# A change to a kernel

A Trainium2 kernel in Tile. Each change is traced through the code before it is run; then its result is given, and at the end why.

## The reference

~~~python
import math
import jax, jax.numpy as jnp
from jax import lax
import numpy as np
D_MODEL = 1024
BATCH = 1
SEQ = 1024
DEPTH = 1
N_ATT_HEADS = 4
ATT_DK = 64
ATT_DV = 2 * ATT_DK
ATT_QK_W = N_ATT_HEADS * 2 * ATT_DK
ATT_V_W = N_ATT_HEADS * ATT_DV
Q_BLOCK = 128
CHUNK = 128
SGU_GROUPS = 4
SGU_GROUP_DIM = 128
SGU_W = SGU_GROUPS * SGU_GROUP_DIM
IN_W = 2 * ATT_QK_W + ATT_V_W + 2 * SGU_W
BRANCH_W = ATT_V_W + SGU_W
N_EXPERTS = 16
CAP_FACTOR = 2
D_FF_EXPERT = 2048
EPS = 1e-6
kernel_name = "hybrid_diffattn_sgu_ec_moe_encoder"
def rms_norm(x, g):
    xf = x.astype(jnp.float32)
    y = xf * lax.rsqrt(jnp.mean(xf * xf, axis=-1, keepdims=True) + EPS)
    return (y * g.astype(jnp.float32)).astype(x.dtype)
def layer_norm(x, g, b):
    xf = x.astype(jnp.float32)
    mu = jnp.mean(xf, axis=-1, keepdims=True)
    xc = xf - mu
    y = xc * lax.rsqrt(jnp.mean(xc * xc, axis=-1, keepdims=True) + EPS)
    return (y * g.astype(jnp.float32) + b.astype(jnp.float32)).astype(x.dtype)
def alibi_slopes(n_heads):
    return jnp.array([2.0 ** (-8.0 * (i + 1) / n_heads) for i in range(n_heads)], dtype=jnp.float32)
def diff_attention(q, k, v, lam, slopes):
    B, S = q.shape[0], q.shape[1]
    nb = S // Q_BLOCK
    q = q * (ATT_DK ** -0.5)
    qb = q.reshape(B, nb, Q_BLOCK, N_ATT_HEADS, 2, ATT_DK).transpose(1, 0, 3, 4, 2, 5)
    kt = k.transpose(0, 2, 3, 1, 4)
    vt = v.transpose(0, 2, 1, 3)
    kpos = jnp.arange(S, dtype=jnp.float32)
    def block(args):
        qblk, start = args
        qpos = start + jnp.arange(Q_BLOCK, dtype=jnp.float32)
        bias = -slopes[:, None, None, None] * jnp.abs(qpos[:, None] - kpos[None, :])
        s = jnp.einsum('bhcqd,bhckd->bhcqk', qblk, kt).astype(jnp.float32) + bias
        p = jax.nn.softmax(s, axis=-1)
        a = p[:, :, 0] - lam * p[:, :, 1]
        return jnp.einsum('bhqk,bhkd->bhqd', a.astype(vt.dtype), vt)
    starts = jnp.arange(nb, dtype=jnp.float32) * Q_BLOCK
    o = lax.map(block, (qb, starts))
    return o.transpose(1, 0, 3, 2, 4).reshape(B, S, N_ATT_HEADS, ATT_DV)
def spatial_gating(u, s, ln_g, ln_b, w_s, b_s):
    B, S, _ = s.shape
    s = layer_norm(s, ln_g, ln_b)
    sc = s.reshape(B, S // CHUNK, CHUNK, SGU_GROUPS, SGU_GROUP_DIM)
    z = jnp.einsum('gts,bcsgd->bctgd', w_s, sc) + b_s.T[None, None, :, :, None]
    return u * z.reshape(B, S, SGU_W)
def expert_choice_ffn(h, w_router, w_gate, w_up, w_down):
    B, S, D = h.shape
    cap = CAP_FACTOR * S // N_EXPERTS
    logits = jnp.einsum('bsd,de->bse', h, w_router).astype(jnp.float32)
    aff = jax.nn.softmax(logits, axis=-1)
    g, idx = lax.top_k(aff.transpose(0, 2, 1), cap)
    xs = jax.vmap(lambda hb, ib: hb[ib])(h, idx)
    a = jnp.einsum('becd,edf->becf', xs, w_gate)
    u = jnp.einsum('becd,edf->becf', xs, w_up)
    y = jnp.einsum('becf,efd->becd', jax.nn.silu(a) * u, w_down)
    y = y * g[..., None].astype(y.dtype)
    return jax.vmap(lambda yb, ib: jnp.zeros((S, D), yb.dtype).at[ib.reshape(-1)].add(yb.reshape(-1, D)))(y, idx)
def setup_inputs(seed: int = 0) -> dict:
    key = jax.random.key(seed)
    ks = jax.random.split(key, 24)
    f32 = jnp.float32
    L, D = DEPTH, D_MODEL
    nrm = lambda k, shape, scale: jax.random.normal(k, shape, f32) * scale
    return {
        "x": jax.random.normal(ks[0], (BATCH, SEQ, D), f32),
        "norm_mix_g": 1.0 + nrm(ks[1], (L, D), 0.02),
        "w_in": nrm(ks[2], (L, D, IN_W), D ** -0.5),
        "w_gate": nrm(ks[3], (L, D, 2 * D), D ** -0.5),
        "b_gate": nrm(ks[4], (L, 2 * D), 0.02),
        "lam_q1": nrm(ks[5], (L, ATT_DK), 0.1),
        "lam_k1": nrm(ks[6], (L, ATT_DK), 0.1),
        "lam_q2": nrm(ks[7], (L, ATT_DK), 0.1),
        "lam_k2": nrm(ks[8], (L, ATT_DK), 0.1),
        "subln_g": 1.0 + nrm(ks[9], (L, ATT_DV), 0.02),
        "sgu_ln_g": 1.0 + nrm(ks[10], (L, SGU_W), 0.02),
        "sgu_ln_b": nrm(ks[11], (L, SGU_W), 0.02),
        "sgu_w": nrm(ks[12], (L, SGU_GROUPS, CHUNK, CHUNK), CHUNK ** -0.5),
        "sgu_b": 1.0 + nrm(ks[13], (L, SGU_GROUPS, CHUNK), 0.02),
        "w_branch": nrm(ks[14], (L, BRANCH_W, D), (BRANCH_W // 2) ** -0.5),
        "w_out": nrm(ks[15], (L, D, D), D ** -0.5),
        "norm_ffn_g": 1.0 + nrm(ks[16], (L, D), 0.02),
        "w_router": nrm(ks[17], (L, D, N_EXPERTS), D ** -0.5),
        "w_e_gate": nrm(ks[18], (L, N_EXPERTS, D, D_FF_EXPERT), D ** -0.5),
        "w_e_up": nrm(ks[19], (L, N_EXPERTS, D, D_FF_EXPERT), D ** -0.5),
        "w_e_down": nrm(ks[20], (L, N_EXPERTS, D_FF_EXPERT, D), D_FF_EXPERT ** -0.5),
        "final_norm_g": 1.0 + nrm(ks[21], (D,), 0.02),
    }
def reference(x, norm_mix_g, w_in, w_gate, b_gate, lam_q1, lam_k1, lam_q2, lam_k2, subln_g,
              sgu_ln_g, sgu_ln_b, sgu_w, sgu_b, w_branch, w_out, norm_ffn_g, w_router,
              w_e_gate, w_e_up, w_e_down, final_norm_g):
    B, S, D = x.shape
    slopes = alibi_slopes(N_ATT_HEADS)
    for l in range(DEPTH):
        h = rms_norm(x, norm_mix_g[l])
        proj = jnp.einsum('bsd,dn->bsn', h, w_in[l])
        o1 = ATT_QK_W
        o2 = o1 + ATT_QK_W
        o3 = o2 + ATT_V_W
        o4 = o3 + SGU_W
        q = proj[..., :o1].reshape(B, S, N_ATT_HEADS, 2, ATT_DK)
        k = proj[..., o1:o2].reshape(B, S, N_ATT_HEADS, 2, ATT_DK)
        v = proj[..., o2:o3].reshape(B, S, N_ATT_HEADS, ATT_DV)
        g_sgu = jax.nn.gelu(proj[..., o3:], approximate=False)
        u, s = g_sgu[..., :SGU_W], g_sgu[..., SGU_W:]
        lambda_init = 0.8 - 0.6 * math.exp(-0.3 * l)
        lam = (jnp.exp(jnp.sum(lam_q1[l].astype(jnp.float32) * lam_k1[l].astype(jnp.float32)))
               - jnp.exp(jnp.sum(lam_q2[l].astype(jnp.float32) * lam_k2[l].astype(jnp.float32)))
               + lambda_init)
        att = diff_attention(q, k, v, lam, slopes)
        att = (rms_norm(att, subln_g[l]) * (1.0 - lambda_init)).reshape(B, S, ATT_V_W)
        sgu = spatial_gating(u, s, sgu_ln_g[l], sgu_ln_b[l], sgu_w[l], sgu_b[l])
        gates = jax.nn.sigmoid(jnp.einsum('bsd,dn->bsn', h, w_gate[l]) + b_gate[l])
        y_att = jnp.einsum('bsc,cd->bsd', att, w_branch[l, :ATT_V_W])
        y_sgu = jnp.einsum('bsc,cd->bsd', sgu, w_branch[l, ATT_V_W:])
        mixed = gates[..., :D] * y_att + gates[..., D:] * y_sgu
        x = x + jnp.einsum('bsd,de->bse', mixed, w_out[l])
        h2 = rms_norm(x, norm_ffn_g[l])
        x = x + expert_choice_ffn(h2, w_router[l], w_e_gate[l], w_e_up[l], w_e_down[l])
    return rms_norm(x, final_norm_g)
_drawn_inputs = setup_inputs
def setup_inputs(seed=0):
    import zlib
    import numpy as np
    out = dict(_drawn_inputs(seed))
    spreads = {}
    factors = {'b_gate': 8.0,
     'lam_q1': 8.0,
     'lam_k2': 3.091,
     'subln_g': 5.011,
     'sgu_ln_g': 6.726,
     'sgu_ln_b': 7.367,
     'sgu_b': 7.644,
     'norm_ffn_g': 4.49,
     'final_norm_g': 2.749}
    for name, (base, spread) in spreads.items():
        noise = np.random.default_rng([zlib.crc32(name.encode()), seed]).standard_normal(out[name].shape)
        drawn = base * np.exp(spread * noise) if base else spread * noise
        out[name] = __import__('jax').numpy.asarray(drawn.astype(out[name].dtype))
    for name, factor in factors.items():
        out[name] = (out[name] * factor).astype(out[name].dtype)
    return out
~~~

## The kernel

This version passes the check below. Parts that the changes do not touch are left out, as marked.

~~~python
import math
from contextlib import ExitStack
import concourse.bass as bass
import concourse.tile as tile
from concourse import mybir
from concourse._compat import with_exitstack
F32 = mybir.dt.float32
F32R = mybir.dt.float32r
BF = mybir.dt.bfloat16
I32 = mybir.dt.int32
AF = mybir.ActivationFunctionType
OP = mybir.AluOpType
AX = mybir.AxisListType
S, D = 1024, 1024
H = 4
E, CAP = 16, 128
EPS = 1e-6
LAMBDA_INIT = 0.2
NSLOT = 32
NEXTRA = 16
POOLC = 768
GSA = (2,) * 10 + (3,) * 3 + (4,) * 3
MSA, ROOM, ROOM0, PF0, PF1, SA0 = 3, 36, 43, 9, 15, 1
WOS = (0, 0, 0, 0, 0, 1, 2, 3)
BGN, BG7, T1, T2, T3 = 4, 3, 2, 2, 4
LAG = 2
FILL = (5, 2, 1, 1) + (1, 0, 1, 0) * 7 + (1, 1, 1, 1, 1)
PU, PS_, PG, PV, PQK, PBS, PBA, PO = 0, 4, 8, 24, 28, 36, 40, 44
NPRE = 52
def slope(h):
    return 2.0 ** (-8.0 * (h + 1) / H)
def f32(ap):
    return ap.bitcast(F32)
@with_exitstack
def block_kernel(ctx, tc, x, wpre, wexp, cols, rows, sguw, out):
    nc = tc.nc
    ctx.enter_context(tc.manual_schedule())
    cst = ctx.enter_context(tc.tile_pool(name="cst", bufs=1))
    big = ctx.enter_context(tc.tile_pool(name="big", bufs=1))
    sml = ctx.enter_context(tc.tile_pool(name="sml", bufs=2))
    pre = ExitStack()
    prp = pre.enter_context(tc.tile_pool(name="prp", bufs=1))
    ext = ExitStack()
    extra = {"pool": ext.enter_context(tc.tile_pool(name="ext0", bufs=1))}
    psp = ctx.enter_context(tc.tile_pool(name="psp", bufs=1, space=bass.MemoryType.PSUM))
    drm = ctx.enter_context(tc.tile_pool(name="drm", bufs=1, space=bass.MemoryType.DRAM))
    def slot(shape, dt, name):
        return big.tile(shape, dt, name=name, tag="s", bufs=NSLOT)
    def slot2(shape, dt, name):
        return extra["pool"].tile(shape, dt, name=name, tag="s2", bufs=NEXTRA)
    def slot3(shape, dt, name):
        return extra["mid"].tile(shape, dt, name=name, tag="s3", bufs=8)
    def pbig(name, shape=(128, 1024)):
        return psp.tile(list(shape), F32, name=name, tag="P", bufs=3)
    def psml(name, shape=(128, 512)):
        return psp.tile(list(shape), F32, name=name, tag="t", bufs=2)
    mm = nc.tensor.matmul
    raw, hi, lo = {}, {}, {}
    state = {"load": 0, "split": 0, "live2": 0}
    where = {0: False, 1: False}
    NPIECE = NPRE + E * 48
    order, place = [], {}
    for j in range(E * 4 + 1):
        if j < E * 4:
            place["gu", j] = NPRE + len(order)
            order += [j * 12 + k for k in range(8)]
        if j > 0:
            place["down", j - 1] = NPRE + len(order)
            order += [(j - 1) * 12 + 8 + k for k in range(4)]
    def load(i):
        in2 = i >= NPRE and state["live2"] < NEXTRA
        state["live2"] += in2
        where[i] = in2
        t = (slot2 if in2 else slot3 if PBS < i < PBA else slot)([128, 1024], F32, "raw")
        src = wpre[i] if i < NPRE else wexp[order[i - NPRE]]
        nc.sync.dma_start(t, src)
        raw[i] = t
    def split(i):
        new = slot3 if PBS < i < PBA else slot
        h = new([128, 1024], F32R, "whi")
        l = new([128, 1024], F32R, "wlo")
        r = raw.pop(i)
        nc.scalar.activation(h, r, AF.Copy)
        nc.vector.tensor_sub(l, r, f32(h))
        hi[i], lo[i] = h, l
        state["live2"] -= where.pop(i)
    def advance(i, sa, ra, end=NPIECE):
        while state["load"] <= min(i + ra, end - 1):
            load(state["load"])
            state["load"] += 1
        while state["split"] <= min(i + sa, end - 1):
            split(state["split"])
            state["split"] += 1
    def stream(i, sa, room):
        while state["split"] <= min(i + sa, NPIECE - 1):
            if state["load"] == state["split"]:
                load(state["load"])
                state["load"] += 1
            split(state["split"])
            state["split"] += 1
        while state["load"] < NPIECE and state["load"] - state["split"] + 2 * (state["split"] - i) < room:
            load(state["load"])
            state["load"] += 1
    def take(i):
        return hi.pop(i), lo.pop(i)
    colt = cst.tile([128, 41 + 128], F32, name="colt")
    nc.gpsimd.dma_start(colt, cols)
    g_mix, b_gate, g_sub, g_ffn = colt[:, 0:8], colt[:, 8:24], colt[:, 24:25], colt[:, 25:33]
    g_fin = colt[:, 161:169]
    w_r = colt[:, 33:161].rearrange("p (k e) -> p k e", k=8)
    ramp = prp.tile([128, 128], F32, name="ramp")
    nc.gpsimd.iota(ramp, pattern=[[1, 128]], base=0, channel_multiplier=-1,
                   allow_small_or_imprecise_dtypes=True)
    ident = cst.tile([128, 128], F32, name="ident")
    nc.vector.tensor_scalar(ident, ramp, 0.0, None, op0=OP.is_equal)
    tri = cst.tile([128, 128], BF, name="tri")
    nc.vector.tensor_scalar(tri, ramp, 0.0, None, op0=OP.is_ge)
    ones_b = cst.tile([128, 128], BF, name="ones_b")
    nc.vector.memset(ones_b, 1.0)
    ones_f = cst.tile([128, 1], F32, name="ones_f")
    nc.vector.memset(ones_f, 1.0)
    slots_f = cst.tile([128, 128], F32, name="slots_f")
    nc.gpsimd.iota(slots_f, pattern=[[1, 128]], base=1, channel_multiplier=0,
                   allow_small_or_imprecise_dtypes=True)
    tabs = prp.tile([128, 1920], F32, name="tabs")
    nc.gpsimd.iota(tabs, pattern=[[1, 1920]], base=-896, channel_multiplier=-1,
                   allow_small_or_imprecise_dtypes=True)
    stat = cst.tile([128, 8, 8], F32, name="stat")
    acc_d = drm.tile([S, D], F32, name="acc_d")
    h2_d = drm.tile([S, D], F32, name="h2_d")
    gate_d = drm.tile([16, 128, 1024], F32, name="gate_d")
    stk_d = drm.tile([15, 128, 1024], F32R, name="stk_d")
    def bcast_row(t, lo_, n):
        nc.gpsimd.dma_start(t, bass.AP(tensor=rows.tensor, offset=rows.offset + lo_, ap=[[0, 128], [1, n]]))
    def rstd_of(dst, ssq, n, eng=None):
        nc.vector.tensor_scalar(dst, ssq, 1.0 / n, EPS, op0=OP.mult, op1=OP.add)
        nc.vector.reciprocal(dst, dst)
        nc.scalar.activation(dst, dst, AF.Sqrt)
    xt = []
    for t in range(8):
        v = slot([128, 1024], F32, "x")
        nc.sync.dma_start(v, x[t * 128:(t + 1) * 128, :])
        xt.append(v)
        if t == 3:
            load(0)
            load(1)
            state["load"] = 2
    hT = [(slot2([128, 1024], F32R, "hTh"), slot2([128, 1024], F32R, "hTl")) for _ in range(8)]
    def norm_x(n):
        for t in range(4 * n, 4 * n + 4):
            j = slot([128, 1024], F32, "junk")
            nc.scalar.activation(j, xt[t], AF.Square, accum_out=stat[:, 0, t:t + 1])
            rstd_of(stat[:, 1, t:t + 1], stat[:, 0, t:t + 1], D)
            nc.vector.tensor_scalar(xt[t], xt[t], stat[:, 1, t:t + 1], None, op0=OP.mult)
    def turn_x(n, k):
        p = psml("pT")
        for j in range(4):
            nc.tensor.transpose(p[:, j * 128:(j + 1) * 128], xt[4 * n + j][:, k * 128:(k + 1) * 128], ident)
        h_, l_ = hT[k][0][:, n * 512:(n + 1) * 512], hT[k][1][:, n * 512:(n + 1) * 512]
        nc.scalar.activation(h_, p, AF.Copy, scale=g_mix[:, k:k + 1])
        nc.vector.scalar_tensor_tensor(l_, p, g_mix[:, k:k + 1], f32(h_), op0=OP.mult, op1=OP.subtract)
    def gemm_k(p, w, n, k):
        ks, ns = slice(k * 128, (k + 1) * 128), slice(n * 512, (n + 1) * 512)
        (wh, wl), (rhh, rhl) = w, hT[k]
        mm(p[:, ns], wh[:, ks], rhh[:, ns], start=(k == 0), stop=False)
        mm(p[:, ns], wh[:, ks], rhl[:, ns], start=False, stop=False)
        mm(p[:, ns], wl[:, ks], rhh[:, ns], start=False, stop=(k == 7))
    def gemm_t(p, w):
        (wh, wl) = w
        for k in range(8):
            ks = slice(k * 128, (k + 1) * 128)
            rhh, rhl = hT[k]
            for a, b, first, last in ((wh, rhh, k == 0, False), (wh, rhl, False, False),
                                      (wl, rhh, False, k == 7)):
                for n in range(2):
                    mm(p[:, n * 512:(n + 1) * 512], a[:, ks], b[:, n * 512:(n + 1) * 512], start=first, stop=last)
    def gemm_n(p, lhs, ws):
        for k in range(8):
            lh, ll = lhs(k)
            wh, wl = ws[k // 2]
            wh, wl = wh[:, (k % 2) * 512:(k % 2 + 1) * 512], wl[:, (k % 2) * 512:(k % 2 + 1) * 512]
            mm(p, lh, wh, start=(k == 0), stop=False)
            mm(p, lh, wl, start=False, stop=False)
            mm(p, ll, wh, start=False, stop=(k == 7))
# ... lines 185 to 187 left out
    def u_out(p):
        u = slot([128, 1024], F32, "uT")
        nc.scalar.activation(u, p, AF.Gelu)
        uT.append(u)
# ... lines 192 to 228 left out
    def col_tok(t):
        return lambda k: (hT[k][0][:, t * 128:(t + 1) * 128], hT[k][1][:, t * 128:(t + 1) * 128])
# ... lines 231 to 233 left out
    for t in range(8):
        p = psml("psn") if t % 2 else pbig("psn", (128, 512))
        v = slot([128, 512], F32, "sn")
        gemm_n(p, col_tok(t), ws)
        nc.scalar.activation(v, p, AF.Gelu, accum_out=stat[:, 2, t:t + 1])
        nc.vector.tensor_scalar(stat[:, 3, t:t + 1], stat[:, 2, t:t + 1], -1.0 / 512, None, op0=OP.mult)
        nc.vector.tensor_scalar(v, v, stat[:, 3, t:t + 1], None, op0=OP.add)
        jk = slot([128, 512], F32, "junk")
        nc.scalar.activation(jk, v, AF.Square, accum_out=stat[:, 4, t:t + 1])
        sn.append(v)
        if t >= 4:
# ... lines 245 to 247 left out
    def norm_s(t):
        nc.vector.scalar_tensor_tensor(sn[t], sn[t], stat[:, 5, t:t + 1], lng[:, 0], op0=OP.mult, op1=OP.mult)
        nc.vector.tensor_add(sn[t], sn[t], lng[:, 1])
    lam = cst.tile([128, 4], F32, name="lam")
    lj = prp.tile([128, 64], F32, name="lj")
    for j in range(2):
        o = 512 + 128 * j
        nc.vector.scalar_tensor_tensor(lj, sgub[:, o:o + 64], 1.0, sgub[:, o + 64:o + 128], op0=OP.mult,
                                       op1=OP.mult, accum_out=lam[:, j:j + 1])
    def gate_block(b):
        advance(PG + b, GSA[b], GSA[b] + 3)
        p = pbig("pg")
        gemm_t(p, take(PG + b))
        g = slot([128, 1024], F32, "gst")
        nc.scalar.activation(g, p, AF.Sigmoid, bias=b_gate[:, b:b + 1])
        nc.gpsimd.dma_start(gate_d[b], g)
    bT = uT
    def spatial(g):
        p = pbig("pz")
        for c in range(8):
            mm(p[:, c * 128:(c + 1) * 128], sn[c][:, g * 128:(g + 1) * 128], swt[:, g, :], start=True, stop=True)
        z = slot([128, 8, 128], F32, "z")
        nc.vector.tensor_tensor(z, p.rearrange("p (c t) -> p c t", c=8),
                                sgub[:, None, g * 128:(g + 1) * 128].to_broadcast([128, 8, 128]), op=OP.add)
        nc.vector.tensor_mul(uT[g], uT[g], z.rearrange("p c t -> p (c t)"))
# ... lines 273 to 301 left out
    def split_b(g):
        bh, bl = slot([128, 1024], F32R, "bh"), slot([128, 1024], F32R, "bl")
        nc.scalar.activation(bh, bT[g], AF.Copy)
        nc.vector.tensor_sub(bl, bT[g], f32(bh))
        bT[g] = None
        bhl.append((bh, bl))
    stk = {}
    for pos, h in enumerate(reversed(range(H))):
        Q = [slot([128, 1024], F32R, f"Q{c}") for c in range(2)]
        K = [slot([128, 1024], F32R, f"K{c}") for c in range(2)]
        LQ = slot([128, 1024], F32R, "LQ")
        LK = slot([128, 1024], F32R, "LK")
        for j, (dst, lw, sc) in enumerate(((Q, LQ, 0.125 / slope(h)), (K, LK, 1.0))):
# ... lines 315 to 317 left out
            for c in range(2):
                r, o = slice(64 * c, 64 * c + 64), slice(64 - 64 * c, 128 - 64 * c)
                nc.scalar.activation(dst[c][r], p[r], AF.Copy, scale=sc)
                nc.vector.scalar_tensor_tensor(lw[r], p[r], sc, f32(dst[c][r]), op0=OP.mult, op1=OP.subtract)
                nc.gpsimd.dma_start(dst[c][o], dst[c][r] if j == 0 else lw[r])
        st = [Q[0], Q[1], K[0], K[1], LQ]
# ... lines 324 to 333 left out
    attp = extra["mid"] = att.enter_context(tc.tile_pool(name="attp", bufs=1))
    oT = []
    steps = [(h, qt) for h in range(H) for qt in range(8)]
    PR, AA, AT, ZZ = {}, {}, {}, {}
    ssq = cst.tile([128, 32], F32, name="ssq")
    zall = cst.tile([128, 2, 32], F32, name="zall")
    def scores(i):
# ... lines 341 to 343 left out
        for c, (Qc, Kc) in enumerate(((Q0, K0), (Q1, K1))):
            p = pbig("pS")
            r = slice(64 * c, 64 * c + 64)
            qs = slice(qt * 128, qt * 128 + 128)
            for n in range(2):
                ns = slice(n * 512, n * 512 + 512)
                mm(p[:, ns], Qc[:, qs], Kc[:, ns], start=True, stop=False)
                mm(p[:, ns], LQ[r, qs], Kc[r, ns], start=False, stop=True)
# ... lines 352 to 354 left out
    def biasmax(i, c):
        h, qt = steps[i]
        if c == 0:
            ZZ[i] = sml.tile([128, 8], F32, name="zz", bufs=4)
        s = slot([128, 1024], F32, "sc")
        nc.vector.tensor_tensor_reduce(s, PR[i][c], tabs[:, 896 - qt * 128:1920 - qt * 128], -slope(h), 3.0e38,
                                       op0=OP.add, op1=OP.min, accum_out=ZZ[i][:, c:c + 1])
        PR[i][c] = s
    def expo(i, c):
        s = PR[i][c]
        nc.scalar.activation(s, s, AF.Exp, bias=ZZ[i][:, c:c + 1], scale=-1.0, accum_out=zall[:, c, i:i + 1])
    def factor(i):
        zz = ZZ[i]
        nc.vector.reciprocal(zz[:, 2:3], zall[:, 1, i:i + 1])
        nc.vector.scalar_tensor_tensor(zz[:, 3:4], zz[:, 2:3], zall[:, 0, i:i + 1], lam[:, 2:3], op0=OP.mult,
                                       op1=OP.mult)
    def weight(i):
        zz = ZZ.pop(i)
        p0, p1 = PR.pop(i)
        a, b = slice(0, POOLC), slice(POOLC, 1024)
        nc.gpsimd.tensor_tensor(p1[:, a], p1[:, a], zz[:, 3:4].to_broadcast([128, POOLC]), op=OP.mult)
        nc.gpsimd.tensor_tensor(p0[:, a], p0[:, a], p1[:, a], op=OP.add)
        nc.vector.scalar_tensor_tensor(p0[:, b], p1[:, b], zz[:, 3:4], p0[:, b], op0=OP.mult, op1=OP.add)
        AA[i] = p0
    def turn(i):
        a = AA[i]
        p = pbig("pA", (128, 8, 128))
        for k in range(8):
            nc.tensor.transpose(p[:, k, :], a[:, k * 128:(k + 1) * 128], ident)
        AA[i] = p
    def a_hi(i):
        qt = steps[i][1]
        if qt % 2 == 0:
            AT[0] = attp.tile([128, 8, 256], F32R, name="aTh", bufs=2)
            AT[1] = attp.tile([128, 8, 256], F32R, name="aTl", bufs=2)
        q2 = (qt % 2) * 128
        nc.scalar.activation(AT[0][:, :, q2:q2 + 128], AA[i], AF.Copy)
    def a_lo(i):
        h, qt = steps[i]
        q2 = (qt % 2) * 128
        nc.vector.tensor_sub(AT[1][:, :, q2:q2 + 128], AA.pop(i), f32(AT[0][:, :, q2:q2 + 128]))
        if qt % 2 == 1:
            for part in range(2):
                todo.append((h, qt // 2, AT[0], AT[1], part))
    todo = []
    OA = {}
# ... lines 401 to 418 left out
    def gate_in(b):
        g = (slot3 if mids[0] else slot)([128, 1024], F32, "gin")
        nc.sync.dma_start(g, gate_d[b])
        return g
    late = []
    mids = [True]
    def flush():
        while late:
            f, *args = late.pop(0)
            f(*args)
    def finish(m, ns, p, dt):
        nc.vector.tensor_mul(m[:, ns], m[:, ns], p)
        if ns.stop == 1024:
            (nc.sync if dt < 6 else nc.gpsimd).dma_start(gate_d[8 + dt], m)
    def branch_b():
        for dt in range(8):
# ... lines 435 to 437 left out
            for n in range(2):
                ns = slice(n * 512, n * 512 + 512)
                p = psml("pys")
                for k in range(4):
# ... lines 442 to 445 left out
                    if k == 1:
                        yield
                late.append((finish, m, ns, p, dt))
                if dt % 2 and n == 0:
                    late.append((advance, PBS + dt // 2 + 1, 0, 1))
                yield
    g_sub8 = cst.tile([128, 1], F32, name="g_sub8")
    nc.vector.tensor_scalar(g_sub8, g_sub, 1.0 - LAMBDA_INIT, None, op0=OP.mult)
    zinv = cst.tile([128, 32], F32, name="zinv")
    ahl = []
    def squares(h):
        sq = slot([128, 1024], F32, "sq")
        nc.scalar.activation(sq, oT[h], AF.Square)
        return sq
    def sumsq(hs, sqs):
        p = pbig("pq", (128, 32))
        for h, sq in zip(hs, sqs):
            for j in range(8):
                mm(p[:, h * 8 + j:h * 8 + j + 1], sq[:, j * 128:(j + 1) * 128], ones_f, start=True,
                   stop=True)
        c = slice(8 * hs[0], 8 * hs[-1] + 8)
        nc.vector.reciprocal(zinv[:, c], zall[:, 0, c])
        nc.vector.tensor_tensor(ssq[:, c], p[:, c], zinv[:, c], op=OP.mult)
        nc.vector.tensor_mul(ssq[:, c], ssq[:, c], zinv[:, c])
        rstd_of(ssq[:, c], ssq[:, c], 128)
        nc.vector.tensor_mul(ssq[:, c], ssq[:, c], zinv[:, c])
    def subln(h):
        ah, al = slot([128, 1024], F32R, "ah"), slot([128, 1024], F32R, "al")
        sq = slot([128, 1024], F32, "sq")
        for n in range(2):
            ns = slice(n * 512, n * 512 + 512)
            p = pbig("pss", (128, 512)) if h < 3 else psml("pss")
            for j in range(4):
                c = h * 8 + n * 4 + j
                nc.tensor.transpose(p[:, j * 128:(j + 1) * 128], ssq[:, c:c + 1].to_broadcast([128, 128]), ident)
            nc.vector.scalar_tensor_tensor(sq[:, ns], oT[h][:, ns], g_sub8, p, op0=OP.mult, op1=OP.mult)
        nc.scalar.activation(ah, sq, AF.Copy)
        nc.vector.tensor_sub(al, sq, f32(ah))
# ... lines 484 to 488 left out
    SQ = {}
    for i in range(-1, n + 2 + LAG):
        if i == -1:
            for _ in range(FILL[0]):
                next(fill, None)
                flush()
        if i + 1 < n:
# ... lines 496 to 504 left out
        for _ in range(FILL[i + 1] if i >= 0 else 0):
            next(fill, None)
        if i + 1 < n:
            biasmax(i + 1, 0)
# ... lines 509 to 527 left out
    for _ in range(4):
        next(fill, None)
        flush()
    sumsq((3,), (sq,))
    for _ in fill:
# ... lines 533 to 539 left out
    extra["pool"] = moe.enter_context(tc.tile_pool(name="ext1", bufs=1))
    srp = moe.enter_context(tc.tile_pool(name="srp", bufs=1))
    mT = [(slot2([128, 8, 128], F32R, "mh"), slot2([128, 8, 128], F32R, "ml")) for _ in range(8)]
    state["live2"] = 16
    def branch_a(p, w, dt, ks):
        for k in ks:
            o = (dt % 2) * 512 + k * 128
            for c, (x_, y_) in enumerate(((0, 0), (0, 1), (1, 0))):
                for n in range(2):
                    ns = slice(n * 512, n * 512 + 512)
                    mm(p[:, ns], w[x_][:, o:o + 128], ahl[k][y_][:, ns], start=(k == 0 and c == 0),
                       stop=(k == 3 and c == 2))
    P, W, G = {}, {}, {}
    def mix(d):
        ga, gb = G[d]
        nc.vector.tensor_mul(ga, ga, P.pop(d))
        (nc.gpsimd if d < 6 else nc.vector).tensor_tensor(ga, ga, gb, op=OP.add)
    def spread(d):
        ga, gb = G.pop(d)
        for t, (mh, ml) in enumerate(mT):
            nc.scalar.activation(mh[:, d, :], ga[:, t * 128:(t + 1) * 128], AF.Copy)
            nc.vector.tensor_sub(ml[:, d, :], ga[:, t * 128:(t + 1) * 128], f32(mh[:, d, :]))
# ... lines 562 to 588 left out
    P = W = None
# ... lines 590 to 592 left out
    wr = cst.tile([128, 8, 16], F32, name="wr")
    nc.vector.tensor_tensor(wr, w_r, g_ffn[:, :, None].to_broadcast([128, 8, 16]), op=OP.mult)
    advance(PO, 7, 7)
    wo = [take(PO + k) for k in range(8)]
    def prefetch(n):
        for _ in range(n):
            load(state["load"])
            state["load"] += 1
    aux = cst.tile([128, 8, 16, 5], BF, name="aux")
    tmp = srp.tile([128, 8, 16], F32, name="auxt")
# ... lines 603 to 606 left out
    affw = srp.tile([128, 8, 32], F32, name="affw")
    nc.vector.memset(affw, 0.0)
    aff = affw[:, :, 0:16]
    theta = cst.tile([16, 1], F32, name="theta")
    sgn = cst.tile([64, 1], F32, name="sgn")
    nc.vector.memset(sgn, -1.0)
    nc.vector.memset(sgn[0:32], 1.0)
    def sort_steps(t, n):
# ... lines 615 to 617 left out
        cur = srp.tile([64, 128], F32, name="row", bufs=2)
        nc.vector.tensor_scalar(cur[:rows_], pt[:rows_], sgn[:rows_] if t == 0 else -1.0, None, op0=OP.mult)
        yield
        dst = srp.tile([64, 128], F32, name="srt", bufs=3)
        for r in range(16):
            yield
            nc.vector.max(dst[:rows_, 8 * r:8 * r + 8], cur[:rows_])
            if r < 15:
                yield
                nx = srp.tile([64, 128], F32, name="srw", bufs=4)
                nc.vector.match_replace(nx[:rows_], dst[:rows_, 8 * r:8 * r + 8], cur[:rows_], -3.0e38)
# ... lines 629 to 631 left out
    def merge_steps(t):
        o = SRT.pop(t)
        if t % 2 and t < 6:
            v = srp.tile([16, 128], F32, name="bit", bufs=4)
            nc.vector.tensor_copy(v, o)
            o = v
            yield
        m = srp.tile([16, 128], F32, name="bit", bufs=4)
        nc.vector.scalar_tensor_tensor(m, o, -1.0, TOP[0], op0=OP.mult, op1=OP.max)
        d = 64 if t < 7 else 0
        while d:
            nx = srp.tile([16, 128], F32, name="bit", bufs=4)
            a = m.rearrange("p (b two d) -> p b two d", two=2, d=d)
            b = nx.rearrange("p (b two d) -> p b two d", two=2, d=d)
            yield
            nc.vector.tensor_tensor(b[:, :, 0], a[:, :, 0], a[:, :, 1], op=OP.max)
            yield
            nc.vector.tensor_tensor(b[:, :, 1], a[:, :, 0], a[:, :, 1], op=OP.min)
            m = nx
            d //= 2
        TOP[0] = m
    SRT, TOP, SG, MG = {}, [None], [], []
    merged = [0]
    def start_sort(t, n):
        g = sort_steps(t, n)
        next(g)
        SG.append(g)
    turn_of = [0]
    def bg(n):
        for _ in range(n):
# ... lines 662 to 670 left out
            of, g = gens[turn_of[0] % len(gens)]
            if next(g, gens) is gens:
                of.remove(g)
    X2, RT = {}, {}
    def load_x(t):
        xr = slot([128, 1024], F32, "xr")
        nc.sync.dma_start(xr, x[t * 128:(t + 1) * 128, :])
        X2[t] = xr
    def out_k(p, t, k, n0, nn):
        mh, ml = mT[t]
        wh, wl = wo[k]
        for a, b, f, l in ((mh, wh, k == 0, False), (mh, wl, False, False), (ml, wh, False, k == 7)):
            for n in range(nn):
                mm(p[:, n * 512:(n + 1) * 512], a[:, k, :], b[:, (n0 + n) * 512:(n0 + n + 1) * 512],
                   start=f, stop=l)
    def route_a(t, h0=0, nh=2):
        xr = X2[t]
        cs = slice(h0 * 512, (h0 + nh) * 512)
        if h0 == 0:
            RT[t] = (slot([128, 8, 128], F32, "xT"), slot([128, 1024], F32, "h2"),
                     sml.tile([128, 8], F32, name="rs", bufs=3))
# ... lines 692 to 695 left out
        if nh == 1:
            nc.scalar.activation(xT[:, 4 * h0:4 * h0 + 4], pt, AF.Copy)
        nc.scalar.activation(h2[:, cs], xr[:, cs], AF.Square, accum_out=rs[:, 6 * h0:6 * h0 + 1])
        if nh == 2:
            nc.scalar.activation(xT, pt, AF.Copy)
        if h0 == 1:
            nc.vector.tensor_add(rs[:, 0:1], rs[:, 0:1], rs[:, 6:7])
        if h0 + nh == 2:
            rstd_of(rs[:, 1:2], rs[:, 0:1], D)
            nc.gpsimd.tensor_tensor(h2, xr, rs[:, 1:2].to_broadcast([128, 1024]), op=OP.mult)
            nc.gpsimd.tensor_tensor(h2, h2, gfb, op=OP.mult)
            nc.gpsimd.dma_start(h2_d[t * 128:t * 128 + 128, :], h2)
    PL = {}
    def logits(t, ks):
        xT = RT[t][0]
        if ks[0] == 0:
            PL[t] = psml("pl", (128, 16))
        for k in ks:
            mm(PL[t], xT[:, k, :], wr[:, k, :], start=(k == 0), stop=(k == 7))
    def route_b(t, n=0):
        rs = RT.pop(t)[2]
        pl = PL.pop(t)
        nc.vector.tensor_reduce(rs[:, 2:3], pl, axis=AX.X, op=OP.max)
        nc.vector.scalar_tensor_tensor(rs[:, 3:4], rs[:, 2:3], -1.0, rs[:, 1:2], op0=OP.mult, op1=OP.mult)
        nc.scalar.activation(aff[:, t, :], pl, AF.Exp, bias=rs[:, 3:4], scale=rs[:, 1:2], accum_out=rs[:, 4:5])
        bg(n)
        nc.vector.reciprocal(rs[:, 5:6], rs[:, 4:5])
        nc.vector.tensor_scalar(aff[:, t, :], aff[:, t, :], rs[:, 5:6], None, op0=OP.mult)
    def store_x(t):
        nc.gpsimd.dma_start(acc_d[t * 128:t * 128 + 128, :], X2[t])
# ... lines 726 to 740 left out
        nc.vector.tensor_add(X2[t], X2[t], p)
        store_x(t)
        state["live2"] -= 2
        prefetch(2)
    P = [pbig("po", (128, 512)) for _ in range(2)]
    for n in range(2):
        for k in range(8):
            if (n, k) == (0, 3):
                route_a(6)
            if (n, k) == (0, 7):
                logits(6, range(8))
                route_b(6, 4)
                nc.scalar.activation(stat[:, 7, 0:1], stat[:, 5, 0:1], AF.Sqrt)
            if (n, k) == (1, 1):
                nc.vector.tensor_add(X2[7][:, 0:512], X2[7][:, 0:512], P[0])
            if (n, k) == (1, 4):
                start_sort(6, 1)
            if (n, k) == (1, 6):
                route_a(7, 0, 1)
            bg(BG7)
            out_k(P[n], 7, k, n, 1)
    nc.vector.tensor_add(X2[7][:, 512:], X2[7][:, 512:], P[1])
    store_x(7)
    logits(7, range(4))
    bg(T1)
    route_a(7, 1, 1)
    bg(T2)
    logits(7, range(4, 8))
    route_b(7, T3)
    start_sort(7, 1)
    while SG or MG or merged[0] < 7:
        bg(1)
    nc.vector.tensor_reduce(theta, TOP[0], axis=AX.X, op=OP.min)
    mT = wo = None
    state["live2"] -= 2
    prefetch(PF1)
    pth = psml("pth", (128, 16))
    nc.tensor.transpose(pth, theta.to_broadcast([16, 128]), ident[:16, :16])
    thbb = pth[:, None, :].to_broadcast([128, 8, 16])
    gt = cst.tile([128, 8, 16], BF, name="gt")
    eq = cst.tile([128, 8, 16], BF, name="eq")
    nc.vector.tensor_tensor(gt, aff, thbb, op=OP.is_gt)
    nc.vector.tensor_tensor(eq, aff, thbb, op=OP.is_equal)
    def prefix(p, m, last, first=True):
        mm(p, tri, m, start=first, stop=False)
        for t in range(1, 8):
            mm(p[:, t:, :], ones_b, m[:, t - 1:t, :].to_broadcast([128, 8 - t, 16]), start=False,
               stop=last and t == 7)
    pg = psml("pc2", (128, 8, 16))
    prefix(pg, gt, True)
    pc = psml("pc", (128, 8, 16))
    for t in range(8):
        mm(pc, ones_b, gt[:, t:t + 1, :].to_broadcast([128, 8, 16]), start=(t == 0), stop=False)
    prefix(pc, eq, True, False)
    nc.vector.tensor_copy(aux[:, :, :, 2], aff)
    nc.vector.tensor_tensor(tmp, aff, aux[:, :, :, 2], op=OP.subtract)
    nc.vector.tensor_copy(aux[:, :, :, 3], tmp)
    nc.vector.tensor_tensor(aux[:, :, :, 4], tmp, aux[:, :, :, 3], op=OP.subtract)
    slotm = cst.tile([128, 8, 16], F32, name="slotm")
    sel = srp.tile([128, 8, 16], F32, name="sel")
    nc.vector.tensor_tensor(slotm, pg, gt, op=OP.mult)
    nc.vector.scalar_tensor_tensor(sel, pc, float(CAP), eq, op0=OP.is_le, op1=OP.mult)
    nc.vector.tensor_tensor(sel, pc, sel, op=OP.mult)
    nc.vector.tensor_add(slotm, slotm, sel)
    IDX, GV, XS, XT, HT, GU = {}, {}, {}, {}, {}, {}
    OH = {}
    def prep(e):
        oh = OH[e] = slot([128, 8, 128], BF, "oh")
        nc.vector.tensor_tensor(oh, slots_f[:, None, :].to_broadcast([128, 8, 128]),
                                slotm[:, :, e:e + 1].to_broadcast([128, 8, 128]), op=OP.is_equal)
    def gather(e):
        oh = OH.pop(e)
        pa = psml("pa", (128, 8))
        for t in range(8):
            mm(pa[:, 0:5], oh[:, t, :], aux[:, t, e, :], start=(t == 0), stop=(t == 7))
        ax = sml.tile([128, 8], F32, name="ax", bufs=3)
        nc.vector.tensor_copy(ax[:, 0:5], pa[:, 0:5])
        idx = sml.tile([128, 1], I32, name="idx", bufs=3)
        nc.vector.scalar_tensor_tensor(idx, ax[:, 0:1], 128.0, ax[:, 1:2], op0=OP.mult, op1=OP.add)
        nc.vector.tensor_add(ax[:, 5:6], ax[:, 2:3], ax[:, 3:4])
        nc.vector.tensor_add(ax[:, 6:7], ax[:, 5:6], ax[:, 4:5])
        xs = slot([128, 1024], F32, "xs")
        nc.gpsimd.indirect_dma_start(out=xs, out_offset=None, in_=h2_d[:, :],
                                     in_offset=bass.IndirectOffsetOnAxis(ap=idx[:, :1], axis=0))
        IDX[e], GV[e], XS[e] = idx, ax[:, 6:7], xs
    def xst(e, parts=(0, 1)):
        if parts[0] == 0:
            XT[e] = slot([128, 8, 128], F32R, "xh"), slot([128, 8, 128], F32R, "xl")
        xh, xl = XT[e]
        for j in parts:
            pt = psml("pxs", (128, 4, 128))
            for k in range(4):
                nc.tensor.transpose(pt[:, k, :], XS[e][:, (4 * j + k) * 128:(4 * j + k + 1) * 128], ident)
            js = slice(4 * j, 4 * j + 4)
            nc.scalar.activation(xh[:, js], pt, AF.Copy)
            nc.vector.tensor_sub(xl[:, js], pt, f32(xh[:, js]))
        if parts[-1] == 1:
            XS.pop(e)
    def gu(e, q, hooks):
        xh, xl = XT[e]
        p = pbig("pgu")
        base = place["gu", e * 4 + q]
        for k in range(8):
            if k in hooks:
                hooks[k]()
            stream(base + k, MSA, ROOM)
            wh, wl = take(base + k)
            for a, b, f, l in ((xh, wh, k == 0, False), (xh, wl, False, False), (xl, wh, False, k == 7)):
                for n in range(2):
                    mm(p[:, n * 512:(n + 1) * 512], a[:, k, :], b[:, n * 512:(n + 1) * 512], start=f, stop=l)
        hh = slot([128, 2, 512], F32, "hh")
        nc.scalar.activation(hh[:, 0], p[:, 0:512], AF.Silu)
        nc.vector.tensor_mul(hh[:, 1], hh[:, 0], p[:, 512:1024])
        HT[e, q] = hh
    Y = {}
    def turn_h(e, q):
        hh = HT[e, q]
        pt = psml("pht", (128, 4, 128))
        for f in range(4):
            nc.tensor.transpose(pt[:, f, :], hh[:, 1, f * 128:(f + 1) * 128], ident)
        ht = slot([128, 2, 4, 128], F32R, "ht")
        nc.scalar.activation(ht[:, 0], pt, AF.Copy)
        nc.vector.tensor_sub(ht[:, 1], pt, f32(ht[:, 0]))
        HT[e, q] = ht
    def down(e, q):
        ht = HT.pop((e, q))
        if q == 0:
            Y[e] = pbig("py")
        p = Y[e]
        base = place["down", e * 4 + q]
        for f in range(4):
            stream(base + f, MSA, ROOM)
            wh, wl = take(base + f)
            st, en = q == 0 and f == 0, q == 3 and f == 3
            for a, b, s_, l in ((0, wh, st, False), (0, wl, False, False), (1, wh, False, en)):
                for n in range(2):
                    mm(p[:, n * 512:(n + 1) * 512], ht[:, a, f, :], b[:, n * 512:(n + 1) * 512],
                       start=s_, stop=l)
        if q == 3 and e < E - 1:
            y = slot([128, 1024], F32, "y")
            nc.scalar.activation(y, p, AF.Copy, scale=GV[e])
            nc.gpsimd.indirect_dma_start(out=acc_d[:, :], out_offset=bass.IndirectOffsetOnAxis(
                ap=IDX[e][:, :1], axis=0), in_=y, in_offset=None, compute_op=OP.add)
            Y.pop(e)
    LAST = []
    def own_rows():
        e = E - 1
        y = slot([128, 1024], F32, "y")
        nc.vector.scalar_tensor_tensor(y, Y[e], GV[e], LAST[0], op0=OP.mult, op1=OP.add)
        j = slot([128, 1024], F32, "fj")
        rs = sml.tile([128, 8], F32, name="rs", bufs=3)
        nc.scalar.activation(j, y, AF.Square, accum_out=rs[:, 0:1])
        yield
        rstd_of(rs[:, 1:2], rs[:, 0:1], D)
        nc.vector.scalar_tensor_tensor(j, y, rs[:, 1:2], LAST[1], op0=OP.mult, op1=OP.mult)
        nc.gpsimd.indirect_dma_start(out=out[:, :], out_offset=bass.IndirectOffsetOnAxis(
            ap=IDX[e][:, :1], axis=0), in_=j, in_offset=None)
    def finals_in():
        gn = slot2([128, 1024], F32, "gn")
        p = pbig("pgn")
        for k in range(8):
            nc.tensor.transpose(p[:, k * 128:(k + 1) * 128], g_fin[:, k:k + 1].to_broadcast([128, 128]), ident)
        nc.scalar.activation(gn, p, AF.Copy)
        own = slot2([128, 1024], F32, "own")
        nc.gpsimd.indirect_dma_start(out=own, out_offset=None, in_=acc_d[:, :],
                                     in_offset=bass.IndirectOffsetOnAxis(ap=IDX[E - 1][:, :1], axis=0))
        LAST.extend((own, gn))
        for t in range(8):
            v = slot2([128, 1024], F32, "fx")
            nc.sync.dma_start(v, acc_d[t * 128:(t + 1) * 128, :])
            LAST.append(v)
    rsf = cst.tile([128, 2, 8], F32, name="rsf")
    def finals_out(ts):
        fx, gn = LAST[2:], LAST[1]
        for t in ts:
            j = slot([128, 1024], F32, "fj")
            nc.scalar.activation(j, fx[t], AF.Square, accum_out=rsf[:, 0, t:t + 1])
        c = slice(ts[0], ts[-1] + 1)
        rstd_of(rsf[:, 1, c], rsf[:, 0, c], D)
        for t in ts:
            nc.vector.scalar_tensor_tensor(fx[t], fx[t], rsf[:, 1, t:t + 1], gn, op0=OP.mult, op1=OP.mult)
            nc.sync.dma_start(out[t * 128:(t + 1) * 128, :], fx[t])
    prep(0)
    gather(0)
    stream(NPRE, SA0, ROOM0)
    xst(0)
    prev = None
    for e in range(E):
        for q in range(4):
            hooks = {}
            if prev:
                hooks[4] = lambda p=prev: turn_h(*p)
            if e + 1 < E:
                hooks.update({0: {1: lambda: prep(e + 1), 6: lambda: gather(e + 1)},
                              2: {6: lambda: xst(e + 1, (0,))},
                              3: {2: lambda: xst(e + 1, (1,))}}.get(q, {}))
            elif q == 3:
                hooks[0] = finals_in
            gu(e, q, hooks)
            if (e, q) == (E - 1, 3):
                stream(NPIECE - 8, 8, ROOM)
            if prev:
                down(*prev)
            prev = (e, q)
    turn_h(*prev)
    finals_out(range(4))
    down(*prev)
    own = own_rows()
    next(own)
    finals_out(range(4, 8))
    for _ in own:
        pass
    moe.close()
def _pack(inputs):
    import numpy as np
    a = {k: np.asarray(v) for k, v in inputs.items()}
    w_in, w_gate, w_br, w_out = a["w_in"][0], a["w_gate"][0], a["w_branch"][0], a["w_out"][0]
    def cols(w):
        return [b.reshape(8, 128, 128).transpose(1, 0, 2).reshape(128, 1024)
                for b in np.split(w, w.shape[1] // 128, axis=1)]
    def wide(w):
        return [w[256 * j:256 * j + 256].reshape(2, 128, 512).transpose(1, 0, 2).reshape(128, 1024)
                for j in range(4)]
    def branch(w):
        v = w.reshape(4, 128, 4, 2, 128).transpose(2, 1, 3, 0, 4)
        return [v[j].reshape(128, 1024) for j in range(4)]
    q, k, v, u, s = (w_in[:, 512 * j:512 * j + 512] for j in range(5))
    qk = [m for pair in list(zip(cols(q), cols(k)))[::-1] for m in pair]
    pre = cols(u) + wide(s) + cols(w_gate) + wide(v) + qk + branch(w_br[512:]) + branch(w_br[:512]) \
        + [w_out[128 * j:128 * j + 128] for j in range(8)]
    wpre = np.stack(pre)
    ex = np.empty((E, 4, 12, 128, 1024), w_out.dtype)
    gate, up, down = a["w_e_gate"][0], a["w_e_up"][0], a["w_e_down"][0]
    ex[:, :, :8, :, :512] = gate.reshape(E, 8, 128, 4, 512).transpose(0, 3, 1, 2, 4)
    ex[:, :, :8, :, 512:] = up.reshape(E, 8, 128, 4, 512).transpose(0, 3, 1, 2, 4)
    ex[:, :, 8:] = down.reshape(E, 4, 4, 128, 1024)
    colv = np.concatenate([a["norm_mix_g"][0].reshape(8, 128).T, a["b_gate"][0].reshape(16, 128).T,
                           a["subln_g"][0].reshape(1, 128).T, a["norm_ffn_g"][0].reshape(8, 128).T,
                           a["w_router"][0].reshape(8, 128, 16).transpose(1, 0, 2).reshape(128, 128),
                           a["final_norm_g"].reshape(8, 128).T], axis=1)
    rowv = np.concatenate([a["sgu_ln_g"][0], a["sgu_ln_b"][0], a["sgu_b"][0].reshape(-1),
                           a["lam_q1"][0], a["lam_k1"][0], a["lam_q2"][0], a["lam_k2"][0],
                           a["norm_ffn_g"][0]])
    sguw = a["sgu_w"][0].transpose(2, 0, 1)
    return [("x", a["x"][0]), ("wpre", wpre), ("wexp", ex.reshape(E * 48, 128, 1024)), ("cols", colv),
            ("rows", rowv), ("sguw", sguw)]
def kernel(**inputs):
    import numpy as _np
    import concourse.bacc as _bacc
    from concourse.bass_utils import run_bass_kernel_spmd as _run
    nc = _bacc.Bacc("TRN2", target_bir_lowering=False, num_devices=1)
    arrays, args = {}, []
    for name, a in _pack(inputs):
        a = _np.ascontiguousarray(a)
        arrays[name] = a
        args.append(nc.dram_tensor(name, a.shape, mybir.dt.from_np(a.dtype), kind="ExternalInput").ap())
    args.append(nc.dram_tensor("out_0", (S, D), F32, kind="ExternalOutput").ap())
    with tile.TileContext(nc) as tc:
        block_kernel(tc, *args)
    r = _run(nc, [arrays], core_ids=[0])
    return r.results[0]["out_0"].reshape(1, S, D)
~~~

## The check

Each version is built for the chip and then run in the instruction-level simulator with its race detector on. The run must end, and the outputs must be finite and agree with the reference within bounds. A version can fail by a data race, a semaphore race, a deadlock, NaN or inf, wrong values, a read of memory that it has not written, or a refusal by the build. The simulator fills memory that was never written with NaN and refuses most reads of bytes that still belong to an earlier tile. Tile gives a tile its slot at its first write; tiles of one tag take their slots in the order in which the code first writes them, while other ready work may be reordered; a deadlock over slots is found when the kernel is built.

## Change 1, to the kernel above

~~~diff
--- before.py
+++ after.py
@@ -22,6 +22,7 @@
 GSA = (2,) * 10 + (3,) * 3 + (4,) * 3
 MSA, ROOM, ROOM0, PF0, PF1, SA0 = 3, 36, 43, 9, 15, 1
 WOS = (0, 0, 0, 0, 0, 1, 2, 3)
+FY = 4
 BGN, BG7, T1, T2, T3 = 4, 3, 2, 2, 4
 LAG = 2
 FILL = (5, 2, 1, 1) + (1, 0, 1, 0) * 7 + (1, 1, 1, 1, 1)
@@ -910,16 +911,15 @@
             nc.sync.dma_start(v, acc_d[t * 128:(t + 1) * 128, :])
             LAST.append(v)
     rsf = cst.tile([128, 2, 8], F32, name="rsf")
-    def finals_out(ts):
-        fx, gn = LAST[2:], LAST[1]
-        for t in ts:
-            j = slot([128, 1024], F32, "fj")
-            nc.scalar.activation(j, fx[t], AF.Square, accum_out=rsf[:, 0, t:t + 1])
-        c = slice(ts[0], ts[-1] + 1)
+    def final_sum(t):
+        j = slot([128, 1024], F32, "fj")
+        nc.scalar.activation(j, LAST[2 + t], AF.Square, accum_out=rsf[:, 0, t:t + 1])
+    def final_out(t):
+        fx, gn = LAST[2 + t], LAST[1]
+        c = slice(t, t + 1)
         rstd_of(rsf[:, 1, c], rsf[:, 0, c], D)
-        for t in ts:
-            nc.vector.scalar_tensor_tensor(fx[t], fx[t], rsf[:, 1, t:t + 1], gn, op0=OP.mult, op1=OP.mult)
-            nc.sync.dma_start(out[t * 128:(t + 1) * 128, :], fx[t])
+        nc.vector.scalar_tensor_tensor(fx, fx, rsf[:, 1, c], gn, op0=OP.mult, op1=OP.mult)
+        nc.sync.dma_start(out[t * 128:(t + 1) * 128, :], fx)
     prep(0)
     gather(0)
     stream(NPRE, SA0, ROOM0)
@@ -943,13 +943,19 @@
                 down(*prev)
             prev = (e, q)
     turn_h(*prev)
-    finals_out(range(4))
+    final_sum(0)
+    for t in range(FY):
+        final_sum(t + 1)
+        final_out(t)
     down(*prev)
     own = own_rows()
     next(own)
-    finals_out(range(4, 8))
-    for _ in own:
-        pass
+    for t in range(FY, 8):
+        if t < 7:
+            final_sum(t + 1)
+        final_out(t)
+        if t == 6:
+            next(own, None)
     moe.close()
 def _pack(inputs):
     import numpy as np
~~~

### Trace

1. The diff by hunk.
   - Hunk 1 adds the Python constant `FY = 4`. No buffer is touched.
   - Hunk 2 replaces `finals_out(ts)` by `final_sum(t)` (an `fj` tile of tag `s`, and `rsf[:, 0, t:t+1]`) and `final_out(t)` (`rsf[:, 1, t:t+1]`, tile `LAST[2 + t]` of tag `s2`, DRAM rows `out[t*128:(t+1)*128]`).
   - Hunk 3 changes the tail order. Sums run one ahead of outputs, the split is at `FY`, and the remainder of `own_rows` is resumed by `next(own, None)` inside the loop at `t == 6`.

2. Is `FY` new and free of clashes? The printed lines use `FILL`, `BGN` and `PF0`, and nothing else printed is called `FY`. It is read only in `range(FY)` and `range(FY, 8)`, so the closing lines are those two.

3. Does every sum run exactly once, before its output? The first loop by hand:
   - `final_sum(0)` comes ahead of the loop.
   - t=0 does sum 1, out 0. t=1 does sum 2, out 1. t=2 does sum 3, out 2. t=3 does sum 4, out 3.
   - After `down` and the first half of `own`, t=4 does sum 5, out 4. t=5 does sum 6, out 5. t=6 does sum 7, out 6. t=7 does no sum, then out 7.
   - Sums 0 to 7 each occur once, and each comes one trip before its output. `rsf[:, 0, t:t+1]` is therefore written by `accum_out` before `rstd_of(rsf[:, 1, c], rsf[:, 0, c], D)` reads it.

4. Are the new operand shapes legal? With `c = slice(t, t + 1)`, `rsf[:, 1, c]` is `[128, 1]` fp32 in SBUF. As the scalar of `scalar_tensor_tensor` it is the same slice as the old `rsf[:, 1, t:t + 1]`. In `rstd_of` it is now one column instead of four, with `tensor_scalar` and `reciprocal` on VectorE and `Sqrt` on ScalarE. All three take a one-column SBUF operand, as `rstd_of(rs[:, 1:2], rs[:, 0:1], D)` already shows in `own_rows`.

5. Does a producer and consumer on the same VectorE queue need a wait that got lost? The Trainium skill's page "VectorE: DVE Perf Modes" warns that a statistic used as the next instruction's scalar operand can be read stale without a semaphore. Here the statistic comes from `nc.scalar.activation(dst, dst, AF.Sqrt)` on ScalarE. No explicit wait was removed by the diff. The accesses go through the tracked tile `rsf`, and Tile generates the semaphores from tile accesses, so this closes.

6. Activation functions now alternate: Square for the next block, then Sqrt for this one. The tables matter for results only if a needed set is absent. The skill's ScalarE page says the compiler back end puts a load before each activation that needs one. Any effect here is time, not values.

7. Slots of tag `s`. Before `down`, five `fj` tiles are first written instead of four; after it, three instead of four. Each `fj` has a single accessor, the Square, so it is released once that ends. Could the fifth one starve `down`? `stream(NPIECE - 8, 8, ROOM)` at `(E - 1, 3)` has already advanced load and split to the end: `min(i + sa, NPIECE - 1)` with i = NPIECE - 8 and sa = 8 gives NPIECE - 1. So `down` only takes tiles that already exist, and the `stream` calls in it do nothing. `final_sum(4)` needs only `LAST[6]`, loaded by `finals_in`, and no later instruction. There is no cycle over slots.

8. Who writes `LAST[2 + t]` before the first read? `finals_in` is `hooks[0]` of `gu(15, 3)`. `LAST.extend((own, gn))` puts own at 0 and gn at 1, and the eight `fx` loads from `acc_d` follow at 2 to 9. So `LAST[2 + t]` and `LAST[1]` are the right tiles. The 10 `slot2` tiles fit the 16 slots of `s2`.

9. What do the `fx` rows contain? In `down`, the scatter into `acc_d` is guarded by `if q == 3 and e < E - 1`. Expert 15 is never added to `acc_d`. Its rows are completed only by `own_rows`: `y = Y[e] * GV[e] + LAST[0]`, normalised, then written to `out[:, :]` at rows `IDX[15]`. Each `out[t*128:...]` store from `final_out(t)` therefore carries rows without expert 15, and the indirect store has to land later to be the last writer of the chosen rows.

10. Is the scatter still after all eight block stores? `own_rows` has one `yield`, placed after the Square. `next(own)` following `down` runs up to it. The second resume runs `rstd_of`, the multiply and the `indirect_dma_start(out=out[:, :], ...)`. The old code did this in `for _ in own`, after `finals_out(range(4, 8))`, hence after stores 0 to 7. The new trips go:
    - t=4: store rows 512–639.
    - t=5: store rows 640–767.
    - t=6: store rows 768–895, then `next(own, None)` issues the scatter.
    - t=7: `final_out(7)` stores rows 896–1023.
    
    The scatter precedes the last block store in program order.

11. What does that ordering do? The scatter names all of `out[:, :]` and the block store names rows 896–1023 of it, a write-after-write overlap. Tile tracks such hazards and keeps traced order, so the sync-queue store of block 7 waits for the gpsimd scatter. No unordered pair results, and neither side waits on a later instruction, so neither a race nor a hang comes of it. The effect is deterministic: in every row of 896–1023 chosen by expert 15, the finished value is replaced by `fx[7]` normalised without expert 15.

12. Is the loss large enough to see? Expert 15 picks `CAP = 128` of 1024 tokens, so block 7 holds about 16 of them on average; having none is vanishingly unlikely. In such a row the missing term is `y * g`, with g among the expert's 128 highest affinities and the input `h2` scaled by a gain near 4.49. This is a whole expert's output, and the normalisation of the row also changes. Such rows differ grossly from the reference, not at rounding level.

13. Does anything later repair those rows? After the loop comes only `moe.close()`. `own` is exhausted by a StopIteration absorbed in `next(own, None)`; nothing writes `out` again. Blocks 0 to 6 are correct, since their stores precede the scatter.

14. PSUM in the tail. `own_rows` reads `Y[15]` in its first half, after `down(15, 3)`, as before, and the new functions use no PSUM at all. No bank is newly shared.

15. Weighing. The left-out parts do not bear on the tail. Shapes, slots, sums and waits close. The one fault is the scatter resumed at `t == 6`, one trip early, which lets the store of block 7 overwrite finished rows on every schedule. The values stay finite and every access is ordered. The forecast is a run that ends with wrong values in roughly sixteen rows of the last block.

Verdict before the run: it gives wrong values (chance of passing: 4 in 100).

### Result

The version gave wrong values.

~~~text
output 0 (1, 1024, 1024): relative error 7.175e-02 (under 2e-2 is asked for); farthest at (0, 971, 507): -5.903675079345703 for 4.737967491149902
~~~

## Trying a fix

Steps 10 and 11 found this fault. The message's row 971 lies in rows 896–1023, which `final_out(7)` stores at t=7, after `next(own, None)` at t=6 issued expert 15's scatter. The relative error 7.175e-02 against 2e-2 fits step 12. The scatter must be resumed after the last block store.

~~~diff
--- before.py
+++ after.py
@@ -955,5 +955,5 @@
             final_sum(t + 1)
         final_out(t)
-        if t == 6:
+        if t == 7:
             next(own, None)
     moe.close()
~~~

With the resumption at t=7 it follows `final_out(7)`, so the indirect store is traced after all eight block stores and is the last writer of every row that expert 15 chose. Sums and outputs keep the interleaving of the change. No tile or slot is added; the scatter waits for the stores through their overlap on `out`, as in the version that passed. The remaining risk is the order of the `fj` tiles before `down`, which closes in step 7. Chance of passing: 96 in 100.

The patched version passed the check.

The run confirms that, with the scatter resumed after `final_out(7)`, the outputs agree within bounds and no race or slot deadlock appears; the patched version was not run on a chip. The patch cures the fault. It gives up the part of the change that let the rest of `own_rows`, its `rstd_of` and multiply included, come ahead of block 7's output. A second `yield` just ahead of the indirect store, resumed after `final_out(7)`, could keep that part.

## Why change 1 failed

The rule that decides the case is Tile's, which tracks write-after-write hazards: of two writes to the same rows, the later traced one stays. `acc_d` never gets expert 15, so the indirect store at the end of `own_rows` must be the last writer of the rows that expert chose. Before the change, `finals_out(range(4, 8))` finished before `for _ in own`, which protected them. A chip obeying the traced order would return the same wrong rows; not run.

The trace in hindsight. The forecast was right. Steps 9 to 11 decided it. The result settles step 11's ordering, since the check reported values and no race, and step 12's judgement that the loss is large enough to see. Recounted: 128 of 1024 tokens over 8 blocks gives 16 per block on average, and 2 + 8 `slot2` tiles are 10 of 16. Step 7's stream bound is NPIECE - 8 + 8, capped at NPIECE - 1, as stated. The verdict did not rest on left-out lines. Step 7 is too wide where it says that each `fj` has a single accessor. That holds for the tiles of `final_sum`, but `own_rows` also makes an `fj` after `down`, which the multiply writes again and the indirect store reads. Its count of three leaves that tile out, as does its count of four for the old code. The tile is in both versions, so the conclusion stands.

To carry over. When a loop is split and a generator's remainder is resumed inside it, find which writer of overlapping output rows must come last, and run the last trip by hand to see that no block store follows it.
